# A change to a kernel

A Trainium2 kernel in raw Bass. Each change is traced through the code before it is run; then its result is given, and at the end why.

## The inputs

From the reference program:

~~~python
D_MODEL = 1024
BATCH = 1
SEQ = 1024
DEPTH = 1
DEC_BATCH = 8
DEC_SEQ = 1
PAST_LEN = 8192
PAGE_SIZE = 128
CHUNK = 128
A_WIDTH = D_MODEL
A_HEADS = 8
A_HEAD_DIM = A_WIDTH // A_HEADS
B_WIDTH = D_MODEL
B_GROUPS = 8
CONV_W = 3
FFN_HIDDEN = ((8 * D_MODEL // 3 + 255) // 256) * 256
EPS = 1e-6
IN_COLS = 2 * A_WIDTH + 3 * B_WIDTH + 2 * D_MODEL
SPLITS = (A_WIDTH, 2 * A_WIDTH, 2 * A_WIDTH + B_WIDTH, 2 * A_WIDTH + 2 * B_WIDTH,
          2 * A_WIDTH + 3 * B_WIDTH, 2 * A_WIDTH + 3 * B_WIDTH + D_MODEL)
kernel_name = "hybrid_sgu_shortconv_decoder_step"
_drawn_inputs = setup_inputs
def setup_inputs(seed: int = 0) -> dict:
    key = jax.random.key(seed)
    ks = jax.random.split(key, 24)
    f32 = jnp.float32
    nrm = lambda k, shape, s: (jax.random.normal(k, shape, f32) * s)
    gain = lambda k, shape: (1.0 + 0.05 * jax.random.normal(k, shape, f32))
    return {
        "x_prompt": nrm(ks[0], (BATCH, SEQ, D_MODEL), 1.0),
        "x_sample": nrm(ks[1], (DEC_BATCH, DEC_SEQ, D_MODEL), 1.0),
        "state_conv": nrm(ks[2], (DEPTH, DEC_BATCH, CONV_W - 1, B_WIDTH), 0.5),
        "mix_pre_g": gain(ks[3], (DEPTH, D_MODEL)),
        "mix_post_g": gain(ks[4], (DEPTH, D_MODEL)),
        "w_in": nrm(ks[5], (DEPTH, D_MODEL, IN_COLS), D_MODEL ** -0.5),
        "sgu_ln_g": gain(ks[6], (DEPTH, A_WIDTH)),
        "sgu_ln_b": nrm(ks[7], (DEPTH, A_WIDTH), 0.02),
        "w_s": nrm(ks[8], (DEPTH, A_HEADS, CHUNK, CHUNK), CHUNK ** -0.5),
        "b_s": 1.0 + nrm(ks[9], (DEPTH, A_HEADS, CHUNK), 0.1),
        "conv_w": nrm(ks[10], (DEPTH, CONV_W, B_WIDTH), CONV_W ** -0.5),
        "w_a_out": nrm(ks[11], (DEPTH, A_WIDTH, D_MODEL), A_WIDTH ** -0.5),
        "w_b_out": nrm(ks[12], (DEPTH, B_WIDTH, D_MODEL), B_WIDTH ** -0.5),
        "w_o": nrm(ks[13], (DEPTH, D_MODEL, D_MODEL), D_MODEL ** -0.5),
        "ffn_pre_g": gain(ks[14], (DEPTH, D_MODEL)),
        "ffn_post_g": gain(ks[15], (DEPTH, D_MODEL)),
        "w_gate": nrm(ks[16], (DEPTH, D_MODEL, FFN_HIDDEN), D_MODEL ** -0.5),
        "w_up": nrm(ks[17], (DEPTH, D_MODEL, FFN_HIDDEN), D_MODEL ** -0.5),
        "w_down": nrm(ks[18], (DEPTH, FFN_HIDDEN, D_MODEL), FFN_HIDDEN ** -0.5),
    }
def setup_inputs(seed=0):
    import zlib
    import numpy as np
    out = dict(_drawn_inputs(seed))
    spreads = {}
    factors = {'sgu_ln_b': 2.875}
    for name, (base, spread) in spreads.items():
        noise = np.random.default_rng([zlib.crc32(name.encode()), seed]).standard_normal(out[name].shape)
        drawn = base * np.exp(spread * noise) if base else spread * noise
        out[name] = __import__('jax').numpy.asarray(drawn.astype(out[name].dtype))
    for name, factor in factors.items():
        out[name] = (out[name] * factor).astype(out[name].dtype)
    return out
~~~

## The kernel

This version passes the check below. Parts that the changes do not touch are left out, as marked.

~~~python
from contextlib import ExitStack
import numpy as np
import concourse.bass as bass
from concourse import mybir
D = 1024
SEQ = 1024
NS = 8
KT = D // 128
FFN = 2816
EPS = 1e-6
SEED = float(0x5F3759DF - (1 << 22) - (1 << 30))
CS = 258
CP = 260
TOK = 4 * CS
MP = KT // 2
J = FFN // 256
COL_U, COL_V, COL_B, COL_C, COL_X, COL_RA, COL_RB = (i * D for i in range(7))
X, Y, Z, W = 0, 1, 2, 3
PBANK = [Z, W, Y, X, Z, Y, X]
PLAIN_BANK = [Z, W, Y, X]
# ... lines 21 to 34 left out
B_U, B_C, B_RA, B_RB, B_A, B_B, B_F = 0, 4, 16, 20, 24, 28, 32
# ... lines 36 to 38 left out
B_D = B_F + 2 * J
B_END = B_D + 3 * MP
# ... lines 41 to 44 left out
both, only = slice(0, 2), (slice(0, 1), slice(1, 2))
RUNS = [(b, both) for b in range(B_F)]
# ... lines 47 to 49 left out
R_LAST = len(RUNS) - 2
BASE, FIRST_RUN, LAST_RUN, SIDX = [0], {}, {}, []
for r, (b, _) in enumerate(RUNS):
    BASE.append(BASE[-1] + (4 if b in QORDER else 7))
    FIRST_RUN.setdefault(b, r)
    LAST_RUN[b] = r
    SIDX.append((SIDX[-1] if SIDX else 0) + (b not in QORDER))
# ... lines 57 to 66 left out
LOADS = [STAGE[:b + 1].count(STAGE[b]) for b in range(B_END)]
def done(run, i):
    return BASE[run] + i + 1
def used(b, pos):
    run = LAST_RUN[b]
    if b not in QORDER:
        return done(run, pos)
    return done(run, max(i for i, n in enumerate(QORDER[b]) if n // 2 == pos // 2))
def places(b):
    if b == B_UP0:
        return [3, 4, 5, 6]
    return [0, 1, 2, 3] if b in QORDER else list(range(7)) if b > B_UP0 else TURNED
def freed(b, pos):
    place = places(b)[pos]
    if b == B_F + 2:
        return used(B_UP0, place - 3) if place >= 3 else done(FIRST_RUN[B_F], 0)
    if b - 1 in QORDER and place >= 4:
        return BASE[FIRST_RUN[b - 1]]
# ... lines 85 to 90 stand in the diff
def ht_set(j):
    return (1, 0)[j] if j < 2 else j
def h_order(mp):
    return QORDER[B_B] if mp == 0 else (0, 3, 1, 2)
def slots_of(b):
    return SLOTS_A if b < B_B else SLOTS_M if b < B_F else SLOTS_B if b < B_D else SLOTS_D[(b - B_D) // MP]
def quarter_slot(b, q):
    return SLOT_A[q] if b < B_B else SLOT_M[q] if b < B_F else q + 4
# ... lines 99 to 110 left out
def build(nc, x_prompt, x_sample, state_conv, mix_pre_g, mix_post_g, w_in, sgu_ln_g, sgu_ln_b, w_s,
# ... lines 112 to 115 left out
    MUL, ADD, SUB = ALU.mult, ALU.add, ALU.subtract
    AX = mybir.AxisListType.X
# ... lines 118 to 125 left out
    with ctx:
        def sem(name):
            return ctx.enter_context(nc.semaphore(name))
# ... lines 129 to 165 left out
        s_a = at("s_a", sa_at, [128, 2, CS])
        s_bc = at("s_bc", sb_at, [128, 2, 2, CS])
        s_b, s_c = s_bc[:, 0], s_bc[:, 1]
# ... lines 169 to 196 left out
        ps = ctx.enter_context(nc.psum_tensor("ps", [128, 8, 512], f32))
        def reg(r, gs):
            return ps[:, 2 * r + gs.start:2 * r + gs.stop, 0:CS]
        def slot(s, part, gs=both, kp=slice(0, MP)):
            return tp[:, s, part, gs, kp, 0:CS]
        def slot_f(s, part, gs=both, kp=slice(0, MP)):
# ... lines 203 to 205 left out
        def slot_v(s, part, gs=both, kp=slice(0, MP)):
# ... lines 207 to 296 left out
        prod_done = sem("prod_done")
        s1_done, u1_done, u2_done, u3_done = sem("s1_done"), sem("u1_done"), sem("u2_done"), sem("u3_done")
        c11_done, c22_done, c12_done, c21_done = sem("c11_done"), sem("c22_done"), sem("c12_done"), sem("c21_done")
# ... lines 300 to 313 left out
        gate_in, h_ready = [sem(f"gate_in{n}") for n in range(4)], sem("h_ready")
        h_hi, h_lo = sem("h_hi"), sem("h_lo")
        o_in = [sem(f"o_in{m}") for m in range(KT)]
        o_hi, o_lo = sem("o_hi"), sem("o_lo")
        o_full, o_sq, o_scaled, o_packed = sem("o_full"), sem("o_sq"), sem("o_scaled"), sem("o_packed")
        post_in, pre2_in = sem("post_in"), sem("pre2_in")
        res_in, x1_saved = [sem("res_in0"), sem("res_in1")], sem("x1_saved")
        x1_done, x1_sq, x1n_ready, x1n_turned, x1n_kept = sem("x1_done"), sem("x1_sq"), sem("x1n_ready"), sem("x1n_turned"), sem("x1n_kept")
        f_hi, f_lo, ft_sum, ft_hi, ft_lo = sem("f_hi"), sem("f_lo"), sem("ft_sum"), sem("ft_hi"), sem("ft_lo")
# ... lines 323 to 329 stand in the diff
        y_out, y_packed, y_rooted, y_scaled, y_pool = sem("y_out"), sem("y_packed"), sem("y_rooted"), sem("y_scaled"), sem("y_pool")
        block = ctx.enter_context(nc.Block())
        def rows_of(t):
            return 128 if t < 8 else NS
        @block.tensor
        def _(pe):
            def three(outs, w_h, w_l, x_h, x_l, first, last):
                ins = None
                for n, (w, x) in enumerate(((w_h, x_h), (w_h, x_l), (w_l, x_h))):
                    for o, xc in zip(outs, x):
                        ins = pe.matmul(o, w, xc, start=first and n == 0, stop=last and n == 2)
# ... lines 341 to 368 left out
            def wv_products(i, x, w, k, first, last):
                for n in range(2):
                    ins = pe.matmul(ps[0:rows_of(V_TILES[i]), 2 * (i % 2) + n, :], x, w[:, k, 512 * n:512 * n + 512], start=first, stop=last)
# ... lines 372 to 443 left out
            def half(r, i, pair, ready=None):
# ... lines 445 to 447 left out
                for a in range(2):
                    pos = 2 * (n // 2) + a
                    pe.wait_ge(w_lo, lo_at(b, pos))
                    if ready:
                        pe.wait_ge(*ready(2 * a + n % 2))
# ... lines 453 to 458 left out
                ins.then_inc(prod_done, 1)
            def bank_free(r, pair):
                b = RUNS[r][0]
                if b in QORDER:
                    if b in BY_ACT:
                        pe.wait_ge(pl_act, PL_ACT[r] + PLAIN_BANK.index(pair) + 1)
                    else:
                        pe.wait_ge(pl_dve, PL_DVE[r] + PLAIN_BANK.index(pair) + 1)
                else:
                    pe.wait_ge({Z: u2_done, W: c22_done, Y: c12_done, X: c21_done}[pair], SIDX[r])
            def product(r, p):
                b, gs = RUNS[r]
# ... lines 471 to 476 stand in the diff
                    pe.wait_ge(u1_done, SIDX[r])
                elif RUNS[r - 1][0] != b:
                    bank_free(r - 1, PBANK[p])
                pair, s = PBANK[p], slots_of(b)[p]
                outs = [ps[:, 2 * pair + c, 0:CS] for c in range(gs.start, gs.stop)]
                w_h, w_l = w_ring(b, p)
                for kp in range(kps(b)):
                    ins = three(outs, w_h[:, kp], w_l[:, kp],
                                *([tp[:, s, part, n, kp, 0:CS] for n in range(gs.start, gs.stop)] for part in range(2)),
                                kp == 0, kp == kps(b) - 1)
                ins.then_inc(prod_done, 1)
            pe.wait_ge(smp_spread, 8)
            pe.wait_ge(v_gelu, 8)
            half(0, 0, Y)
            pe.wait_ge(v_gelu, 9)
            half(0, 1, X)
            pe.wait_ge(bias_ready, 1)
            pe.wait_ge(v_norm, 9)
            mix(0, Z)
            half(0, 2, W)
            pe.wait_ge(mix_out, 1)
            half(0, 3, Z)
            pe.wait_ge(pl_act, 2)
            mix(1, Y)
            mix(2, X)
            pe.wait_ge(pl_act, 4)
            half(1, 0, Z)
            pe.wait_ge(mix_out, 3)
            mix(3, X)
            half(1, 1, W)
            pe.wait_ge(mix_out, 2)
            half(1, 2, Y)
            pe.wait_ge(pl_act, 5)
            mix(4, Z)
            pe.wait_ge(mix_out, 4)
            half(1, 3, X)
            pe.wait_ge(pl_act, 6)
            mix(5, W)
            for r in (2, 3):
                for p in range(7):
# ... lines 517 to 521 left out
                    if r == 2 and p == 5:
                        pe.wait_ge(u2_done, 1)
                        mix(6, Z)
                        pe.wait_ge(c22_done, 1)
                        mix(7, W)
            for r in range(B_C, B_A):
                for p in range(7):
# ... lines 529 to 531 left out
                    if r == B_RA + 1 and p == 5:
                        pe.wait_ge(tail_ready, KT)
                        pe.wait_ge(c22_done, SIDX[r])
                        pe.transpose(ps[0:(2 + NS) * KT, 2 * W, 0:128], tail[:, :, :].rearrange("p j m -> p (j m)"), ident[:, :]) \
# ... lines 536 to 580 left out
            for j, k in enumerate(O_LOADS):
                for i, pair in ((0, Z), (1, Y)):
# ... lines 583 to 585 left out
            for i in range(2, 9):
                if i == 2:
                    bank_free(B_F - 1, X)
                    bank_free(B_F - 1, W)
                    pe.wait_ge(o_packed, 17)
                elif i == 3:
# ... lines 592 to 599 left out
            r = FIRST_RUN[B_F]
            for i in range(4):
                if i == 0:
                    pe.wait_ge(o_scaled, 7)
                elif i == 1:
# ... lines 605 to 618 left out
            for r in range(r + 4, R_LAST):
                b = RUNS[r][0]
                for p in range(7):
                    if b == B_F + 2 and p in (1, 3, 4, 6):
                        pe.wait_ge(ft_lo, (1, 3, 4, 6).index(p) + 1)
                    if b in (B_D, B_D + MP, B_D + 2 * MP):
                        pe.wait_ge(t_lo, 7 * ((b - B_D) // MP) + p + 1)
# ... lines 626 to 654 left out
            for p in range(7):
                product(R_LAST, p)
            for p in range(7):
                product(R_LAST + 1, p)
                if p == 3:
                    pe.wait_ge(c22_done, SIDX[R_LAST])
                    y_total(0)
            pe.wait_ge(c21_done, SIDX[R_LAST])
            for n, u in enumerate(Y_ORDER):
                if n == 4:
                    y_total(1)
                for v in (2 * n, 2 * n + 1):
                    if 3 <= v < 6:
                        pe.wait_ge((u2_done, c12_done, c21_done)[v - 3], SIDX[R_LAST + 1])
                    turn_y(v, u)
        @block.sync
        def _(sp):
# ... lines 672 to 681 left out
            def load(b):
                if b < B_C:
                    src = columns(w_in[0], COL_U + 256 * b)
                elif b < B_RA:
                    src = columns(w_in[0], (COL_C, COL_X, COL_B)[(b - B_C) % 3] + 256 * ((b - B_C) // 3))
                elif b < B_A:
                    src = columns(w_in[0], (COL_RA, COL_RB)[(b - B_RA) // MP] + 256 * (b % MP))
                elif b < B_F:
                    src = columns((w_a_out, w_b_out)[(b - B_A) // MP][0], 256 * (b % MP))
                elif b < B_D:
                    src = columns((w_gate, w_up)[(b - B_F) % 2][0], 256 * ((b - B_F) // 2))
                else:
                    src = columns(w_down[0], 256 * ((b - B_D) % MP), 2 * K_FIRST[(b - B_D) // MP], 2 * kps(b))
# ... lines 695 to 701 left out
                elif b == B_F + 3:
                    sp.wait_ge(x1n_ready, 9)
                    sp.wait_ge(x1_saved, 16 * 9)
                elif b >= 2:
# ... lines 706 to 760 left out
            def bt_load(t):
                sp.wait_ge(ht_saved[t], 16 * MP)
                sp.wait_ge(prod_done, done(B_B - 1, 3 + t))
                sp.dma_start(slot_f(SLOT_M[4 + t], 1), bt_dram[t]).then_inc(total_in[t], 16)
            def gate_load(b, parts=None):
                for i, n in enumerate(parts or (QORDER[b - 1] if b - 1 in QORDER else SPILL)):
                    if b == B_A:
                        sp.wait_ge(q_saved[n], 16 * 3 * MP)
                    elif b - 1 in QORDER:
# ... lines 770 to 788 left out
            for b in range(B_A, B_F):
                if b == B_A + 1:
                    sp.wait_ge(prod_done, BASE[B_A + 1])
# ... lines 792 to 794 left out
                if b == B_B - 1:
                    for i, n in enumerate((3, 0, 2)):
                        sp.wait_ge(prod_done, done(b, i))
# ... lines 798 to 800 left out
            def o_load(m):
                if m == 0:
                    sp.wait_ge(w_lo, HI_AT[B_F - 1])
                else:
                    sp.wait_ge(prod_done, done(B_F - 1, {2: 1, 1: 3, 3: 4, 4: 4, 5: 5, 6: 6, 7: 6}[m]))
# ... lines 806 to 850 left out
            def operand_load(n, src, counted, s, free):
                kp = kps(B_D + MP * n)
                sp.wait_ge(prod_done, free)
# ... lines 854 to 863 left out
            EARLY = (B_D - 5, B_D + 1, B_D + MP + 1)
            for b in range(B_F + 2, B_END):
                last = b + 1 in (B_D, B_D + MP, B_D + 2 * MP)
                if b + 2 < B_END:
                    load(b + 2)
                r, j, n = LAST_RUN[b], (b - B_F) // 2, (b + 1 - B_D) // MP
                spills = b < B_D and (b - B_F) % 2
                if last:
                    total_load(n, 1, done(r, 0))
                    row_load(n, 2, done(r, 1))
                if spills:
                    spill_hidden(j, 0)
                if last:
                    total_load(n, 3, done(r, 2))
                    total_load(n, 4, done(r, 3))
                if spills:
                    spill_hidden(j, 1)
                if last:
                    row_load(n, 5, done(r, 4))
                if spills:
                    spill_hidden(j, 2)
                if last:
                    total_load(n, 6, done(r, 5))
# ... lines 887 to 896 left out
                if b in EARLY:
                    n = EARLY.index(b)
                    row_load(n, 0, BASE[LAST_RUN[(B_UP0, B_D - 1, B_D + MP - 1)[n]] + 1])
# ... lines 900 to 906 left out
            def y_store(v):
# ... lines 908 to 914 left out
                else:
                    b, gg, cols = y_tile(u)
                    first = 256 * (2 * gg + b) + cols.start
                    dst, rows = y_prompt[0, first:first + 128, columns], 128
                sp.dma_start(dst, y_rows[u][0:rows, columns]).then_inc(y_out, 16)
            sp.wait_ge(prod_done, BASE[FIRST_RUN[B_D + 2 * MP]])
# ... lines 921 to 926 left out
            sp.wait_ge(prod_done, done(R_LAST, 2))
            x1_load(6)
            x1_load(7)
            sp.wait_ge(prod_done, done(R_LAST, 5))
# ... lines 931 to 938 left out
        def _(pool):
# ... lines 940 to 945 left out
            for part, (smp, ready) in enumerate(((smp_hi, xn_hi_done), (smp_lo, xn_lo_done))):
                pool.wait_ge(ready, 1)
# ... lines 948 to 977 left out
            for part, ready in enumerate((h_hi, h_lo)):
                pool.wait_ge(ready, 16)
# ... lines 980 to 985 left out
            def sum_square(e):
                if e not in FIRST_SQUARES:
# ... lines 988 to 993 left out
                    pool.tensor_tensor(total, total, ysq(n % 2)[:, gs], ADD).then_inc(y_added, 1)
            for b in range(B_F + 2, B_END):
                if b > B_D + 2 * MP:
                    e = 4 * (b - 1 - B_D - 2 * MP)
# ... lines 998 to 1019 left out
            for v in range(0, 18, 3):
# ... lines 1021 to 1027 left out
                pool.tensor_tensor(y, y, y_tmp[v // 3 % 2][0:rows, :], ADD).then_inc(y_pool, 1)
# ... lines 1029 to 1049 left out
        def _(act):
# ... lines 1051 to 1068 left out
            def hi(b, p):
# ... lines 1070 to 1073 left out
                elif b in QORDER or p in (0, 2, 6):
# ... lines 1075 to 1083 left out
                elif b and b != B_F:
                    act.wait_ge(prod_done, freed(b, p))
                act.activation(w_ring(b, p, kp)[0], src, ACT.Copy).then_inc(w_hi, 1)
            def prepare(b, first=0, last=7):
                for p in range(first, min(last, 4 if b in QORDER else 7)):
                    hi(b, p)
            def s1(r):
                gs = RUNS[r][1]
                act.wait_ge(prod_done, done(r, 0))
                if SIDX[r] > 1:
                    act.wait_ge(c21_done, SIDX[r] - 1)
                act.activation(s_a[:, gs], reg(Z, gs), ACT.Copy).then_inc(s1_done, 1)
# ... lines 1096 to 1125 left out
            def u_plain(r, i, bank):
                act.wait_ge(prod_done, done(r, i))
                if 4 * r + i >= 2:
                    act.wait_ge(u_prod, 4 * r + i - 1)
                act.activation(q[:, i % 2], reg(bank, both), ACT.Gelu_apprx_tanh).then_inc(pl_act, 1)
            def u_gelu(n, ready, r):
                act.wait_ge(ready, SIDX[r])
                act.activation(q[:, n], q[:, n], ACT.Gelu_apprx_tanh).then_inc(u_act, 1)
            act.wait_ge(vs_out, 16)
            u_plain(0, 0, Y)
            u_plain(0, 1, X)
            prepare(1, 0, 2)
            u_plain(0, 2, W)
            tx_split(0)
            u_plain(0, 3, Z)
            prepare(1, 2)
            tx_split(1)
            u_plain(1, 0, Z)
            prepare(2, 0, 1)
            tx_split(2)
            u_plain(1, 1, W)
            prepare(2, 1, 3)
            u_plain(1, 2, Y)
            prepare(2, 3, 5)
            tx_split(3)
            u_plain(1, 3, X)
            prepare(2, 5)
            for r in range(2, B_C):
                s1(r)
                prepare(r + 1, 0, 2)
                u_gelu(0, c11_done, r)
                prepare(r + 1, 2, 4)
                u_gelu(1, c22_done, r)
                prepare(r + 1, 4, 5)
                u_gelu(0, c12_done, r)
                prepare(r + 1, 5)
                u_gelu(1, c21_done, r)
# ... lines 1163 to 1165 left out
            def a_split(n):
# ... lines 1167 to 1169 left out
                else:
                    act.wait_ge(prod_done, done(B_A - 1, {0: 0, 2: 2, 3: 5}[n]))
# ... lines 1172 to 1174 left out
            def gate(n, ready, r):
                act.wait_ge(ready, SIDX[r])
# ... lines 1177 to 1182 left out
            for r in range(B_RA, B_A):
# ... lines 1184 to 1192 left out
                gate(0, c11_done, r)
# ... lines 1194 to 1200 left out
                gate(3, c22_done, r)
                if not last:
                    prepare(r + 1, 5, 6)
                if r == B_RA + 1:
                    act.wait_ge(tail_turned, 1)
                    act.wait_ge(b_ready, 4 * MP)
                    act.activation(tail_out[:, :], ps[0:(2 + NS) * KT, 2 * W, 0:128], ACT.Copy).then_inc(tail_copied, 1)
# ... lines 1208 to 1212 left out
                gate(1, c12_done, r)
# ... lines 1214 to 1218 left out
                gate(2, c21_done, r)
# ... lines 1220 to 1243 left out
            def h_split(mp, i):
                n = h_order(mp)[i]
                act.wait_ge(h_ready, 4 * mp + i + 1)
                act.wait_ge(prod_done, done(B_F - 1, mp - 1) if mp else done(B_B, 1))
# ... lines 1248 to 1304 left out
            def x1n_keep(i):
                t = O_TILES[i]
                act.wait_ge(x1n_turned, i + 1)
                first, second = x1n_banks(i)
                if t == 8:
                    rows = bank_pair(first, NS).rearrange("p k (g b i) -> p b g k i", g=2, b=2)
# ... lines 1311 to 1313 left out
                else:
                    b, gg, off = home(t)
                    dst = g[:, :, b, gg, off:off + 128]
                    if second == first + 1:
                        ins = act.activation(dst, bank_pair(first), ACT.Copy)
                    else:
                        for n, bank in enumerate((first, second)):
# ... lines 1321 to 1329 left out
            def silu_plain(r, i):
                n, gs = QORDER[B_F][i], RUNS[r][1]
                act.wait_ge(prod_done, done(r, i))
                act.activation(q[:, n, gs], reg(PLAIN_BANK[i], gs), ACT.Silu).then_inc(pl_act, 1)
# ... lines 1334 to 1364 left out
            r = FIRST_RUN[B_F]
# ... lines 1366 to 1389 left out
            def silu(n, ready, r):
                act.wait_ge(ready, SIDX[r])
                act.activation(q[:, n], q[:, n], ACT.Silu).then_inc(silu_ready, 1)
            def t_split(n, p):
                s, ks = SLOTS_D[n][p], slice(0, kps(B_D + MP * n))
# ... lines 1395 to 1410 left out
            for j in range(1, J):
                b = B_F + 2 * j
                r = FIRST_RUN[b]
# ... lines 1414 to 1417 left out
                silu(0, c11_done, r)
                prepare(b + 1, 2, 5)
                silu(3, c22_done, r)
                prepare(b + 1, 5, 6)
                silu(1, c12_done, r)
                prepare(b + 1, 6)
                silu(2, c21_done, r)
                if j < J - 1:
                    s1(r + 1)
                    prepare(b + 2)
                else:
                    t_begin(0, r + 1, b + 2)
            def sq_gain(e):
                m, b, gs = y_event(e)
# ... lines 1432 to 1438 stand in the diff
                    dst = ysq(n % 2)
                    if n >= 2:
                        act.wait_ge(y_added, n - 1)
                act.activation(dst[:, gs], g[:, m, b, gs], ACT.Square).then_inc(y_sq, 1)
                if e != 18:
                    gain(e)
            def gain(e):
                m, b, gs = y_event(e)
                act.activation(g[:, m, b, gs], g[:, m, b, gs], ACT.Copy, scale=par[:, P_OUT + m:P_OUT + m + 1]).then_inc(y_gained, 1)
            for b in range(B_D, B_END - 1):
                r, (kb, mp) = FIRST_RUN[b], divmod(b - B_D, MP)
# ... lines 1450 to 1482 left out
            s1(R_LAST)
# ... lines 1484 to 1486 left out
            s1(R_LAST + 1)
# ... lines 1488 to 1500 left out
        def _(dve):
# ... lines 1502 to 1506 left out
            def rsqrt(y, less_half, t):
                link(dve.tensor_scalar(y.bitcast(i32), less_half.bitcast(i32), -0.5, SEED, MUL, ADD))
                for _ in range(3):
                    newton(y, less_half, t)
            def newton(y, less_half, t):
                link(dve.tensor_scalar(t, y, y, less_half, MUL, MUL))
                link(dve.tensor_scalar(y, t, 1.5, y, ADD, MUL))
            def row_root(i):
# ... lines 1515 to 1517 left out
                link(dve.tensor_scalar(a, small[0:rows, i:i + 1], -0.5 / D, -0.5 * EPS, MUL, ADD))
# ... lines 1519 to 1538 left out
            def v_layer_norm(i):
# ... lines 1540 to 1546 left out
                link(dve.tensor_scalar(a, small[0:rows, 37:38], EPS, -0.5, ADD, MUL))
# ... lines 1548 to 1561 left out
            for i in range(9):
# ... lines 1563 to 1568 left out
                if i == 0:
# ... lines 1570 to 1572 left out
                    dve.tensor_tensor(v_smp[0:NS, :], v_smp[0:NS, :], ln_b[0:NS, :], ADD).then_inc(vs_ready, 1)
                if i == 7:
# ... lines 1575 to 1580 left out
                    dve.tensor_tensor(mix_s[:, :, :], mix_s[:, :, :], mix_b[:, :, 0:1].to_broadcast((128, KT, NS)), ADD).then_inc(const_copied, 1)
            def tx_total(n):
                x_q0, x_q1, x_q2, x_q3, t1, t2, t3, t4 = SLOT_A
                q1, q3 = slot_f(t3, 1), slot_f(t3, 0)
                if n == 0:
                    dve.tensor_tensor(q1, slot_v(x_q1, 0), slot_v(x_q1, 1), ADD)
                    link(dve.tensor_tensor(q3, slot_v(x_q3, 0), slot_v(x_q3, 1), ADD))
                    link(dve.tensor_tensor(slot_f(t1, 1), q1, slot_v(x_q0, 0), SUB))
                    ins = dve.tensor_tensor(slot_f(t1, 1), slot_f(t1, 1), slot_v(x_q0, 1), SUB)
                elif n == 1:
                    dve.wait_ge(tx_sum, 1)
                    ins = dve.tensor_tensor(slot_f(t2, 1), q3, slot_f(t1, 1), SUB)
                elif n == 2:
                    ins = dve.tensor_tensor(slot_f(t3, 1), q3, q1, SUB)
                else:
                    dve.wait_ge(tx_sum, 2)
                    link(dve.tensor_tensor(slot_f(t4, 1), slot_v(x_q2, 0), slot_f(t2, 1), SUB))
                    ins = dve.tensor_tensor(slot_f(t4, 1), slot_f(t4, 1), slot_v(x_q2, 1), ADD)
# ... lines 1599 to 1603 left out
            def sums(b, i):
# ... lines 1605 to 1607 left out
                dve.wait_ge(prod_done, freed(b, p))
# ... lines 1609 to 1611 left out
                if i == 0:
                    ins = dve.tensor_tensor(out, a21, a22, ADD)
                elif i == 1:
                    dve.wait_ge(s_sum, SUM_BASE[b] + 1)
                    ins = dve.tensor_tensor(out, ring(ring_f, b, 1, kp), a11, SUB)
                elif i == 2:
# ... lines 1618 to 1622 left out
            def c11(r, dst):
                gs = RUNS[r][1]
                dve.wait_ge(prod_done, done(r, 2))
                dve.wait_ge(s1_done, SIDX[r])
                dve.tensor_tensor(dst, reg(Y, gs), s_a[:, gs], ADD).then_inc(c11_done, 1)
            def u1(r):
                gs = RUNS[r][1]
                dve.wait_ge(prod_done, done(r, 3))
                dve.wait_ge(c11_done, SIDX[r])
                dve.tensor_tensor(s_a[:, gs], reg(X, gs), s_a[:, gs], ADD).then_inc(u1_done, 1)
            def u3(r, dst):
                gs = RUNS[r][1]
                dve.wait_ge(u1_done, SIDX[r])
                dve.tensor_tensor(dst, reg(W, gs), s_a[:, gs], ADD).then_inc(u3_done, 1)
            def u2(r):
                gs = RUNS[r][1]
                dve.wait_ge(prod_done, done(r, 4))
                dve.wait_ge(u3_done, SIDX[r])
                dve.tensor_tensor(s_a[:, gs], reg(Z, gs), s_a[:, gs], ADD).then_inc(u2_done, 1)
            def c22(r, dst):
                gs = RUNS[r][1]
                dve.wait_ge(u2_done, SIDX[r])
                dve.tensor_tensor(dst, reg(W, gs), s_a[:, gs], ADD).then_inc(c22_done, 1)
            def c12(r, dst):
                gs = RUNS[r][1]
                dve.wait_ge(u3_done, SIDX[r])
                dve.wait_ge(prod_done, done(r, 5))
                dve.tensor_tensor(dst, reg(Y, gs), dst, ADD).then_inc(c12_done, 1)
            def c21(r, dst):
                gs = RUNS[r][1]
                dve.wait_ge(prod_done, done(r, 6))
                dve.tensor_tensor(dst, reg(X, gs), s_a[:, gs], ADD).then_inc(c21_done, 1)
            def mix_evict(m, r):
                heads = gv[:, :, 128 * m:128 * m + 128]
                dve.wait_ge(mixed, m + 1)
                dve.scalar_tensor_tensor(heads, bank_pair(2 * r), par[:, P_LN + m:P_LN + m + 1],
                                         mix_b[:, m:m + 1, :].to_broadcast((128, 8, 128)), MUL, ADD).then_inc(mix_out, 1)
# ... lines 1660 to 1675 left out
            dve.tensor_tensor(mix_b[:, :, :], mix_b[:, :, :], bank_pair(4), ADD).then_inc(bias_ready, 1)
            tx_total(0)
            dve.wait_ge(bias_ready, 1)
            mix_evict(0, Z)
# ... lines 1680 to 1683 left out
            mix_evict(1, Y)
            mix_evict(2, X)
# ... lines 1686 to 1688 left out
            mix_evict(3, X)
# ... lines 1690 to 1694 left out
            mix_evict(4, Z)
# ... lines 1696 to 1699 left out
            mix_evict(5, W)
# ... lines 1701 to 1703 left out
            for r in range(2, B_C):
# ... lines 1705 to 1707 left out
                c11(r, q[:, 0])
# ... lines 1709 to 1712 left out
                u3(r, q[:, 0])
                sums(r + 1, 1)
                u2(r)
                c22(r, q[:, 1])
# ... lines 1717 to 1719 left out
                c12(r, q[:, 0])
                sums(r + 1, 3)
                if r == 2:
                    mix_evict(6, Z)
                    mix_evict(7, W)
# ... lines 1725 to 1727 left out
                c21(r, q[:, 1])
                dve.wait_ge(u_act, at_r + 4)
                u_product(2 * r + 1, 0, q[:, 1])
            def middle(r, nb, dst):
                u1(r)
                u3(r, dst)
                sums(nb, 1)
                u2(r)
            def c_run(r, mp):
# ... lines 1737 to 1742 left out
                c11(r, q[:, 0])
                middle(r, r + 1, q[:, 1])
                c22(r, q[:, 3])
                sums(r + 1, 2)
                c12(r, q[:, 1])
                sums(r + 1, 3)
                c21(r, q[:, 2])
# ... lines 1750 to 1754 left out
            def conv(mp, a, taps):
# ... lines 1756 to 1762 left out
                for k in taps:
                    tap = par[:, P_CONV + KT * k + m:P_CONV + KT * k + m + 1]
                    rows = c_in[:, a, k:k + SEQ].rearrange("p (g b t) -> p g b t", g=2, b=2)
                    if k:
                        dve.wait_ge(conv_step, 3 * m + k)
                        for gg in range(2):
                            dve.scalar_tensor_tensor(out_s[:, gg], smp[k][:, gg], tap, out_s[:, gg], MUL, ADD)
                            ins = dve.scalar_tensor_tensor(out[:, gg], rows[:, gg], tap, out[:, gg], MUL, ADD)
# ... lines 1771 to 1775 left out
            def x_run(r, mp):
# ... lines 1777 to 1780 left out
                c11(r, s_b[:, :])
                dve.wait_ge(c11_done, SIDX[r])
                cx_product(2 * mp, 0, 0, s_b, 0).then_inc(cx_done, 1)
                middle(r, r + 1, s_c[:, :])
                dve.wait_ge(cx_done, 4 * mp + 1)
                c22(r, s_b[:, :])
                sums(r + 1, 2)
                dve.wait_ge(c22_done, SIDX[r])
                cx_product(2 * mp + 1, 1, 1, s_b, 3).then_inc(cx_done, 1)
                c12(r, s_c[:, :])
                sums(r + 1, 3)
                dve.wait_ge(c12_done, SIDX[r])
                cx_product(2 * mp, 0, 1, s_c, 1).then_inc(cx_done, 1)
                conv(mp, 0, (0,))
                c21(r, s_b[:, :])
                dve.wait_ge(c21_done, SIDX[r])
                cx_product(2 * mp + 1, 1, 0, s_b, 2).then_inc(cx_done, 1)
            def b_run(r, mp):
                conv(mp, 0, (1, 2))
                sums(r + 1, 0)
                c11(r, s_b[:, :])
                dve.wait_ge(conv_step, 6 * mp + 3)
                dve.wait_ge(c11_done, SIDX[r])
                dve.tensor_tensor(q[:, 0], s_b[:, :], q[:, 0], MUL).then_inc(b_ready, 1)
                u1(r)
                u3(r, s_c[:, :])
# ... lines 1807 to 1812 left out
                c22(r, s_b[:, :])
                sums(r + 1, 2)
                dve.wait_ge(c22_done, SIDX[r])
                dve.tensor_tensor(q[:, 3], s_b[:, :], q[:, 3], MUL).then_inc(b_ready, 1)
                c12(r, s_c[:, :])
                sums(r + 1, 3)
                dve.wait_ge(c12_done, SIDX[r])
                dve.tensor_tensor(q[:, 1], s_c[:, :], q[:, 1], MUL).then_inc(b_ready, 1)
                dve.wait_ge(b_ready, 4 * mp + 2)
                c21(r, s_b[:, :])
                dve.wait_ge(c21_done, SIDX[r])
                dve.tensor_tensor(q[:, 2], s_b[:, :], q[:, 2], MUL).then_inc(b_ready, 1)
# ... lines 1825 to 1850 left out
            def at_total(n):
                dve.wait_ge(prod_done, done(B_A - 1, (1, 3, 4, 6)[n]))
# ... lines 1853 to 1864 left out
            for n, r in enumerate(range(B_RA, B_A)):
# ... lines 1866 to 1874 left out
                c11(r, q[:, 0])
# ... lines 1876 to 1878 left out
                u3(r, q[:, 1])
# ... lines 1880 to 1885 left out
                c22(r, q[:, 3])
                sums(r + 1, 2)
                c12(r, q[:, 1])
                sums(r + 1, 3)
                c21(r, q[:, 2])
            def a_plain(i):
                n = QORDER[B_A][i]
                dve.wait_ge(prod_done, done(B_A, i))
# ... lines 1894 to 1896 left out
                dve.tensor_tensor(g[:, n // 2, n % 2], reg(PLAIN_BANK[i], both), q[:, n], MUL).then_inc(pl_dve, 1)
            def a_gate(r, n, src, ready):
                mp = r - B_A
                dve.wait_ge(ready, SIDX[r])
# ... lines 1901 to 1926 left out
            for r in range(B_A + 1, B_B):
# ... lines 1928 to 1932 left out
                c11(r, s_b[:, :])
                a_gate(r, 0, s_b[:, :], c11_done)
                u1(r)
                u3(r, s_c[:, :])
# ... lines 1937 to 1941 left out
                c22(r, s_b[:, :])
                sums(r + 1, 2)
                a_gate(r, 3, s_b[:, :], c22_done)
                c12(r, s_c[:, :])
                sums(r + 1, 3)
                a_gate(r, 1, s_c[:, :], c12_done)
# ... lines 1948 to 1950 left out
                c21(r, s_b[:, :])
                a_gate(r, 2, s_b[:, :], c21_done)
                if r == B_A + 1:
                    b_rest(0)
                elif last:
# ... lines 1956 to 1962 left out
            for i, n in enumerate(QORDER[B_B]):
                part, tmp = g[:, n // 2, n % 2], (s_b, s_c)[i % 2]
                dve.wait_ge(prod_done, done(B_B, i))
# ... lines 1966 to 1968 left out
                dve.tensor_tensor(tmp, reg(PLAIN_BANK[i], both), q[:, n], MUL).then_inc(pl_dve, 1)
                dve.wait_ge(pl_dve, PL_DVE[B_B] + i + 1)
                dve.tensor_tensor(part, part, tmp, ADD).then_inc(h_ready, 1)
                sums(B_B + 1, i)
                bt_rest(i)
            def b_gate(r, i, src, ready):
                mp, n = r - B_B, (0, 3, 1, 2)[i]
                part = g[:, 2 * mp + n // 2, n % 2]
                dve.wait_ge(ready, SIDX[r])
# ... lines 1978 to 1980 left out
                dve.tensor_tensor(part, part, src, ADD).then_inc(h_ready, 1)
            for mp, r in enumerate(range(B_B + 1, B_F), 1):
# ... lines 1983 to 1988 left out
                c11(r, s_b[:, :])
                b_gate(r, 0, s_b[:, :], c11_done)
                u1(r)
                u3(r, s_c[:, :])
# ... lines 1993 to 1996 left out
                elif last:
# ... lines 1998 to 2001 left out
                c22(r, s_b[:, :])
                sums(r + 1, 2)
                b_gate(r, 1, s_b[:, :], c22_done)
# ... lines 2005 to 2007 left out
                c12(r, s_c[:, :])
                sums(r + 1, 3)
                b_gate(r, 2, s_c[:, :], c12_done)
# ... lines 2011 to 2014 left out
                c21(r, s_b[:, :])
                b_gate(r, 3, s_b[:, :], c21_done)
            for step in range(12, 16):
                h_rest(step)
            def o_root(i, col, ready):
# ... lines 2020 to 2022 left out
                dve.wait_ge(ready, 2 * i + 1)
                dve.tensor_scalar(a, small[0:rows, col:col + 1], -0.5 / D, -0.5 * EPS, MUL, ADD)
                dve.wait_ge(ready, 2 * i + 2)
# ... lines 2026 to 2028 left out
            def x1(i):
# ... lines 2030 to 2038 left out
                dve.tensor_tensor(sums, sums, on_rows[0:rows], ADD).then_inc(x1_done, 1)
# ... lines 2040 to 2055 left out
            def o_fold(i):
# ... lines 2057 to 2061 left out
                dve.tensor_tensor(whole, whole, low, ADD).then_inc(o_packed, 1)
            for i in range(9):
# ... lines 2064 to 2066 left out
                elif i == 5:
# ... lines 2068 to 2071 left out
            def up_plain(r, i):
                n, gs = QORDER[B_UP0][i], RUNS[r][1]
                dve.wait_ge(prod_done, done(r, i))
                dve.wait_ge(pl_act, PL_ACT[r - 1] + i + 1)
                dve.tensor_tensor(q[:, n, gs], reg(PLAIN_BANK[i], gs), q[:, n, gs], MUL).then_inc(pl_dve, 1)
            def ft_total(n):
# ... lines 2078 to 2080 left out
                elif n == 1:
                    dve.wait_ge(ft_sum, 1)
                    ins = dve.tensor_tensor(slot_f(1, 1), x1n_both(1, 1), slot_f(0, 1), SUB)
                elif n == 2:
                    dve.wait_ge(prod_done, done(LAST_RUN[B_F], 3))
# ... lines 2086 to 2093 left out
            r = FIRST_RUN[B_F]
# ... lines 2095 to 2116 left out
            def t_rest(n, p):
                s, ks = SLOTS_D[n][p], slice(0, kps(B_D + MP * n))
# ... lines 2119 to 2128 left out
            for j in range(1, J):
                b = B_F + 2 * j
                r = FIRST_RUN[b]
# ... lines 2132 to 2137 left out
                c11(r, q[:, 0])
                middle(r, b + 1, q[:, 1])
                c22(r, q[:, 3])
                sums(b + 1, 2)
                c12(r, q[:, 1])
                sums(b + 1, 3)
                c21(r, q[:, 2])
# ... lines 2145 to 2148 left out
                def hidden(n, i, ready):
                    dve.wait_ge(silu_ready, 4 * (j - 1) + 1 + i)
                    dve.wait_ge(ready, SIDX[r + 1])
# ... lines 2152 to 2161 left out
                c11(r + 1, hq[:, 0])
                hidden(0, 0, c11_done)
# ... lines 2164 to 2166 left out
                u3(r + 1, hq[:, 1])
# ... lines 2168 to 2171 left out
                c22(r + 1, hq[:, 3])
                sums(b + 2, 2)
                hidden(3, 1, c22_done)
                if last:
                    t_rest(0, 2)
                c12(r + 1, hq[:, 1])
                sums(b + 2, 3)
                hidden(1, 2, c12_done)
                if last:
                    t_rest(0, 3)
                c21(r + 1, hq[:, 2])
                dve.wait_ge(hid_ready, 4 * (j - 1) + 3)
                hidden_total(j, 0, hq)
                hidden(2, 3, c21_done)
                if last:
                    t_rest(0, 4)
                hidden_total(j, 2, hq)
# ... lines 2189 to 2214 stand in the diff
                if n is not None:
                    t_rest(n, 1)
# ... lines 2217 to 2239 stand in the diff
                dve.wait_ge(y_root, n + 1)
                dve.tensor_scalar(base, total, -0.5 / D, -0.5 * EPS, MUL, ADD)
                link(dve.reciprocal(inv_y, sq))
                link(dve.tensor_tensor(tmp, inv_y, inv_y, MUL))
                link(dve.tensor_tensor(tmp, tmp, base, MUL))
                dve.scalar_tensor_tensor(inv_y, tmp, 1.5, inv_y, ADD, MUL).then_inc(y_rooted, 1)
                dve.wait_ge(y_rooted, n + 1)
            def y_unit(v):
# ... lines 2248 to 2252 left out
                dve.scalar_tensor_tensor(y, ps[0:rows, y_bank(v), :], y_scale_of(u), y, MUL, ADD).then_inc(y_done, 1)
            for b in range(B_D, B_D + MP):
                r, m, mp = FIRST_RUN[b], 2 * (b - B_D), b - B_D
# ... lines 2256 to 2261 left out
                elif mp == 1:
                    for n in range(4):
                        dve.wait_ge(ht_saved[n], 16 * (MP + J))
                c11(r, g[:, m, 0])
# ... lines 2266 to 2270 left out
                u3(r, g[:, m, 1])
# ... lines 2272 to 2279 left out
                c22(r, g[:, m + 1, 1])
                sums(b + 1, 2)
                if mp == MP - 1:
                    t_rest(1, 2)
                c12(r, g[:, m, 1])
                sums(b + 1, 3)
                if mp == MP - 1:
                    t_rest(1, 3)
                if mp == 0:
# ... lines 2289 to 2300 stand in the diff
                if v % 3:
                    y_unit(v)
_INS = ["x_prompt", "x_sample", "state_conv", "mix_pre_g", "mix_post_g", "w_in", "sgu_ln_g", "sgu_ln_b", "w_s", "b_s",
        "conv_w", "w_a_out", "w_b_out", "w_o", "ffn_pre_g", "ffn_post_g", "w_gate", "w_up", "w_down"]
_OUTS = [("y_prompt", (1, SEQ, D)), ("y_sample", (NS, 1, D)), ("conv_prompt", (1, 1, 2, D)),
         ("conv_sample", (1, NS, 2, D)), ("v_sample", (1, NS, 1, D))]
def kernel(**inputs):
    import concourse.bacc as bacc
    from concourse.bass_utils import run_bass_kernel_spmd as run
# ... lines 2310 to 2318 left out
    r = run(nc, [arrays], core_ids=[0])
    return tuple(r.results[0]["out_" + name] for name, _ in _OUTS)
~~~

## The check

Each version is built for the chip and then run in the instruction-level simulator with its race detector on. The run must end, and the outputs must be finite and agree with the reference within bounds. A version can fail by a data race, a semaphore race, a deadlock, NaN or inf, wrong values, a read of memory that it has not written, or a refusal by the build. The simulator fills memory that was never written with NaN and refuses most reads of bytes that still belong to an earlier tile. The race detector takes semaphore waits and drains, with what follows from them, as order. Queue order serves between TensorE's matmuls and transposes, except in the row-tile case below; on another engine it does not order a compute instruction's write after an earlier compute instruction's read, whatever the distance. It also counts as data races, when nothing orders them, two engines on one PSUM bank and 32-partition quadrant, reads included; two matmuls from different row tiles of one tiling mode into one bank and quadrant; and two Pool instructions in which different Q7 cores both read or both write the same 16 partitions, the cores being counted from each operand's start partition. A wait on an engine's compute instruction covers its earlier compute instructions. Most reads of SBUF or PSUM bytes last written under another tensor's name are refused, padding included.

## Change 1, to the kernel above

~~~diff
--- before.py
+++ after.py
@@ -85,6 +85,8 @@
     return used(b - 1, places(b - 1).index(place))
 def lo_at(b, pos):
     return HI_AT[b] + 1 + (pos if b in QORDER else LO_ORDER.index(pos))
+def parts_of(r):
+    return 4 * (r - FIRST_RUN[B_D + MP])
 def kps(b):
     n = max(b - B_D, 0) // MP
     return K_FIRST[n + 1] - K_FIRST[n] if b >= B_D else MP
@@ -323,7 +325,7 @@
         silu_ready, hid_ready = sem("silu_ready"), sem("hid_ready")
         hid_saved = [sem(f"hid_saved{n}") for n in range(4)]
         first_in, ht_ready, ht_saved = sem("first_in"), sem("ht_ready"), [sem(f"ht_saved{t}") for t in range(4)]
-        d_tmp, d_acc = sem("d_tmp"), sem("d_acc")
+        d_part = sem("d_part")
         y_sq, y_gained, y_added, y_sum, y_root = sem("y_sq"), sem("y_gained"), sem("y_added"), sem("y_sum"), sem("y_root")
         pre_first = sem("pre_first")
         x1_in, y_turned, y_done = [sem("x1_in0"), sem("x1_in1"), sem("x1_in2")], sem("y_turned"), sem("y_done")
@@ -471,6 +473,8 @@
                 pe.wait_ge(w_lo, lo_at(b, p))
                 if p == 4:
                     pe.wait_ge(s1_done, SIDX[r])
+                    if b >= B_D + MP:
+                        pe.wait_ge(d_part, parts_of(r) + 1)
                 elif p == 5:
                     pe.wait_ge(c11_done, SIDX[r])
                 elif p == 6:
@@ -1432,7 +1436,8 @@
                 n = squares_before(e)
                 if e < 4:
                     act.wait_ge(hid_ready, 4 * (J - 1))
-                act.wait_ge(d_acc, e + 1)
+                run = FIRST_RUN[B_D + 2 * MP + e // 4] if e < 12 else R_LAST + (e - 12) // 4
+                act.wait_ge((c11_done, c22_done, c12_done, c21_done)[e % 4], SIDX[run])
                 if e in FIRST_SQUARES:
                     dst = ysum(b)
                 else:
@@ -2189,26 +2194,30 @@
                 hidden_total(j, 1, hq)
                 dve.wait_ge(hid_ready, 4 * j)
                 hidden_total(j, 3, hq)
-            def gather(m, b, src, gs, ready):
-                dve.tensor_tensor(g[:, m, b, gs], g[:, m, b, gs], src[:, gs], ADD).then_inc(ready, 1)
-            def down_rest(r, ready, count, n=None, first=None):
+            def down_rest(r, n=None, first=None):
                 b, gs = RUNS[r]
-                m = 2 * ((b - B_D) % MP)
+                m, parts = 2 * ((b - B_D) % MP), parts_of(r)
                 nb = b + 1 if r < R_LAST else None
+                c_11, c_12, c_21, c_22 = (g[:, m + a, c, gs] for a, c in ((0, 0), (0, 1), (1, 0), (1, 1)))
                 if first is not None:
                     t_rest(first, 4)
+                dve.wait_ge(prod_done, done(r, 0))
+                dve.tensor_tensor(c_11, reg(Z, gs), c_11, ADD).then_inc(d_part, 1)
                 sums(nb, 0)
                 if n is not None:
                     t_rest(n, 0)
-                if count:
-                    dve.wait_ge(ready, count)
-                c11(r, s_b[:, gs])
-                dve.wait_ge(c11_done, SIDX[r])
-                gather(m, 0, s_b, gs, ready)
+                dve.wait_ge(prod_done, done(r, 1))
+                dve.tensor_tensor(c_12, reg(W, gs), c_12, ADD).then_inc(d_part, 1)
+                dve.wait_ge(prod_done, done(r, 2))
+                dve.wait_ge(d_part, parts + 1)
+                dve.tensor_tensor(c_11, reg(Y, gs), c_11, ADD).then_inc(c11_done, 1)
                 if first is not None:
                     t_rest(first, 5)
+                dve.wait_ge(s1_done, SIDX[r])
                 u1(r)
-                u3(r, s_c[:, gs])
+                dve.wait_ge(d_part, parts + 2)
+                dve.wait_ge(u1_done, SIDX[r])
+                dve.tensor_tensor(c_12, c_12, s_a[:, gs], ADD).then_inc(u3_done, 1)
                 sums(nb, 1)
                 if first is not None:
                     t_rest(first, 6)
@@ -2217,23 +2226,23 @@
                 if r > R_LAST:
                     y_root_of(0)
                 u2(r)
-                dve.wait_ge(ready, count + 1)
-                c22(r, s_b[:, gs])
+                dve.wait_ge(u2_done, SIDX[r])
+                dve.tensor_tensor(c_22, c_22, s_a[:, gs], ADD).then_inc(d_part, 1)
                 sums(nb, 2)
-                dve.wait_ge(c22_done, SIDX[r])
-                gather(m + 1, 1, s_b, gs, ready)
+                dve.wait_ge(d_part, parts + 3)
+                dve.tensor_tensor(c_22, reg(W, gs), c_22, ADD).then_inc(c22_done, 1)
                 if n is not None:
                     t_rest(n, 2)
-                c12(r, s_c[:, gs])
+                dve.tensor_tensor(c_21, c_21, s_a[:, gs], ADD).then_inc(d_part, 1)
+                dve.wait_ge(prod_done, done(r, 5))
+                dve.wait_ge(u3_done, SIDX[r])
+                dve.tensor_tensor(c_12, reg(Y, gs), c_12, ADD).then_inc(c12_done, 1)
                 sums(nb, 3)
-                dve.wait_ge(c12_done, SIDX[r])
-                gather(m, 1, s_c, gs, ready)
                 if n is not None:
                     t_rest(n, 3)
-                dve.wait_ge(ready, count + 2)
-                c21(r, s_b[:, gs])
-                dve.wait_ge(c21_done, SIDX[r])
-                gather(m + 1, 0, s_b, gs, ready)
+                dve.wait_ge(prod_done, done(r, 6))
+                dve.wait_ge(d_part, parts + 4)
+                dve.tensor_tensor(c_21, reg(X, gs), c_21, ADD).then_inc(c21_done, 1)
             def y_root_of(n):
                 base, sq, inv_y, tmp = y_small(n)
                 total = ps[:, 6 + n, 0:4 + n]
@@ -2289,12 +2298,11 @@
                     dve.wait_ge(hid_saved[2], 16 * J)
                 c21(r, g[:, m + 1, 0])
             for i in range(MP):
-                down_rest(FIRST_RUN[B_D + MP + i], d_tmp, 4 * i, 2 if i == MP - 1 else None, None if i else 1)
-            dve.wait_ge(d_tmp, 4 * MP)
+                down_rest(FIRST_RUN[B_D + MP + i], 2 if i == MP - 1 else None, None if i else 1)
             for i in range(MP - 1):
-                down_rest(FIRST_RUN[B_D + 2 * MP + i], d_acc, 4 * i, None, None if i else 2)
-            down_rest(R_LAST, d_acc, 12)
-            down_rest(R_LAST + 1, d_acc, 16)
+                down_rest(FIRST_RUN[B_D + 2 * MP + i], None, None if i else 2)
+            down_rest(R_LAST)
+            down_rest(R_LAST + 1)
             for v in range(18):
                 if v == 8:
                     y_root_of(1)
~~~

### Trace

1. The hunks in order.
- `parts_of(r)` is new: 4 × (r − FIRST_RUN[B_D+MP]), the count of `d_part` before run r.
- Semaphores `d_tmp` and `d_acc` give way to `d_part`.
- `product`, p == 4: a new wait `d_part >= parts_of(r)+1` for b ≥ B_D+MP.
- `sq_gain` on ScalarE: the wait on `d_acc` becomes a wait on c11/c22/c12/c21_done at `SIDX[run]`.
- `gather` goes. `down_rest` adds straight into four `g` blocks and newly reads banks Z and W early. `s_b` and `s_c` leave it.
- The second half of `down_rest` changes likewise for c_22, c_21 and c_12.
- The callers lose `ready` and `count`, and `dve.wait_ge(d_tmp, 4 * MP)` goes.

2. Numbers. MP = 4, J = 11, B_D = 54, B_D+MP = 58, B_END = 66. `down_rest` runs for b = 58..61, 62..64, then R_LAST and R_LAST+1, whose b is set in lines left out; `R_LAST = len(RUNS) - 2` and `range(B_D, B_END - 1)` fit b = 65 split by `gs`. With consecutive runs, parts = 0, 4, 8, 12, 16, 20, 24, 28, 32. Each call increments `d_part` four times (c_11, c_12, c_22, c_21), so the counts match. All increments come from VectorE, and no wait asks for a count that the same call issues later.

3. Values. PBANK gives P0→Z, P1→W, P2→Y, P3→X, P4→Z, P5→Y, P6→X. Old: C11 = P2+P0. `u1`: s_a = P0+P3. `u3`: P1+s_a, plus P5 in `c12`. `u2`: s_a += P4. C22 = P1+s_a, C21 = P6+s_a. New: c_11 += P0, += P2. c_12 += P1, += s_a (before `u2`), += P5. c_22 += s_a (after `u2`), += P1. c_21 += s_a, += P6. Blocks: (m,0), (m,1), (m+1,0), (m+1,1) agree with the old `gather` calls. Only the order of rounding differs; the dtype of `g` is left out.

4. Operands. Each new instruction has at most one PSUM input, and the SBUF pairs `g`/`s_a` were the shape of the old `gather` with `s_b[:, gs]`. The `g` blocks are written first by the b = 54..57 loop through `c11(r, g[:, m, 0])` and its kin.

5. The new read of Z, `dve.tensor_tensor(c_11, reg(Z, gs), c_11, ADD)`. Is it ordered against TensorE? It waits `done(r, 0)`, and product 4 waits `d_part >= parts+1` before it overwrites Z. That side is closed.

6. Who else touches Z after product 0? ScalarE's `s1(r)`: `act.wait_ge(prod_done, done(r, 0))`, `act.wait_ge(c21_done, SIDX[r] - 1)`, then `act.activation(s_a[:, gs], reg(Z, gs), ACT.Copy)`. It reads banks 2Z + gs on all 128 partitions, the very banks of the new VectorE read.

7. Does anything order the two reads? Take r = FIRST_RUN[58]. On VectorE, the lines before the Z read are the previous run's `c21`, `t_rest(1, 4)` and the wait on `done(r, 0)`. The wait `s1_done >= SIDX[r]` comes only later, just before `u1(r)`. Could `done(r, 0)` carry s1(r)? No: s1(r) itself waits for that count. On ScalarE, s1(r) waits for `c21_done >= SIDX[r]-1`, the VectorE instruction before the Z read, and the diff adds no `d_part` wait to `s1`. Both reads are released by the same two events.

8. Could a left-out line close it? The body of `t_rest` and ScalarE's lines 1450 to 1482 are left out, so the runs with `first` set (b = 58, 62) cannot be settled. For b = 59, `first` is None: the order on VectorE is the c21 add of run 58, the wait on `done(r, 0)`, the Z read, with nothing between. `s1_done` must reach SIDX[r] for every run because `u1` and product 4 need it, so s1(r) runs. The unchanged lines cannot name `d_part`, which is new. Any wait before s1(r) on a later VectorE result of run r: `sums(nb, 0)` follows the Z read, and a `prepare` for nb issued before s1(r) would cover it, but the printed pattern is `s1(r + 1)` then `prepare(b + 2)`. At R_LAST and R_LAST+1 there is no next block to prepare. The printed lines leave the two reads unordered. The Trainium skill, page "PSUM — Partial Sum Buffer", states that a ScalarE read and a VectorE read of one bank and quadrant collide, and the check counts this as a data race, reads included. In the old code VectorE first touched Z in `u2`, behind `c11`'s wait on `s1_done`.

9. R_LAST+1 and R_LAST use different `gs`, hence different banks; each still has its own pair of reads on bank 2Z+gs.

10. The early read of W waits `done(r, 1)`. W is next written by product 1 of the next run, behind `bank_free` on `c22_done`, which follows this read on VectorE and so covers it. The banks of `turn_y` are left out; `y_total(0)` waits `c22_done >= SIDX[R_LAST]` as before.

11. Y and X. Product 5 waits `c11_done`, now posted by the second c_11 add, which reads Y. The next run's Y and X writes wait `c12_done` and `c21_done`, posted by the reads of those banks.

12. `s_a` reuse. `u2` overwrites `s_a` after `dve.wait_ge(u3_done, SIDX[r])`, and `u3_done` is posted by the c_12 add that reads it. s1(r+1) waits `c21_done`, which covers the c_22 and c_21 reads. `u1` writes `s_a` after the new `s1_done` wait.

13. Read after write on `g`. Within a call each second add waits on `d_part` or `u3_done`. Across runs, block m = 6 of b = 61 is reread at b = 65; the waits on `d_part` in b = 62 cover all earlier VectorE work, so the lost `d_tmp` wait is not needed. For b = 57 to 58 the blocks differ (m = 6 against m = 0). R_LAST+1 touches the other `gs`.

14. `sq_gain`. e = 0..11 map to b = 62..64, e = 12..15 to R_LAST, e = 16..19 to R_LAST+1. The order c11, c22, c12, c21 is that of the old `gather` calls, and each semaphore is posted by the last add into its block. No cycle: these waits point at VectorE instructions that sit no later than the old `d_acc` increments sat.

15. Weighing. Values, counts and bank reuse against TensorE hold, and no deadlock shows. The one fault is the pair of steps 6 to 8: VectorE's new read of Z beside ScalarE's copy in `s1`, with no semaphore between them, present on every schedule. The forecast is a data race on PSUM bank Z, at b = 58 or at the latest b = 59.

Verdict before the run: it fails with a data race (chance of passing: 6 in 100).

### Result

The version failed with a data race.

~~~text
PsumBankConflict: PSUM bank conflict (core 0): Activation READ(ps) and the earlier DVE READ(ps) both use PSUM bank 4, partitions 0-31, and nothing orders them: the earlier instruction is DVE instruction #1336 and engine Activation is only synchronized with DVE instructions through #1334.
Prior Instruction I-21222 : DVE TensorTensor wait:S[prod_done]>=397 out=[dt.float32@g_62_set:[[8256, 128], [1, 516]]] in=[dt.float32@ps_set+2048:[[4096, 128], [512, 2], [1, 258]], dt.float32@g_62_set:[[8256, 128], [1, 516]]] op=AluOpType.add  update:S[d_part]++1
Current Instruction I-17515 : ACT Activation wait:S[c21_done]>=52 out=[dt.float32@s_a_78_set:[[516, 128], [1, 516]]] in=[dt.float32@ps_set+2048:[[4096, 128], [512, 2], [1, 258]], 0, 1, 0] func=ActivationFunctionType.Copy  update:S[s1_done]++1
~~~

## Trying a fix

Steps 6 to 8 found this: bank 4 is Z, `prod_done` 397 is `done(r, 0)` of block 58, and `s1` waits only for `c21_done` 52, the run before. A repair can order both reads; `down_rest` already waits for `s1_done`, only too late.

~~~diff
--- before.py
+++ after.py
@@ -2203,4 +2203,5 @@
                     t_rest(first, 4)
                 dve.wait_ge(prod_done, done(r, 0))
+                dve.wait_ge(s1_done, SIDX[r])
                 dve.tensor_tensor(c_11, reg(Z, gs), c_11, ADD).then_inc(d_part, 1)
                 sums(nb, 0)
@@ -2214,5 +2215,4 @@
                 if first is not None:
                     t_rest(first, 5)
-                dve.wait_ge(s1_done, SIDX[r])
                 u1(r)
                 dve.wait_ge(d_part, parts + 2)
~~~

VectorE now reads Z only after ScalarE's copy has posted `s1_done`, in every call of `down_rest`; `u1` stays covered because the wait precedes it. No count changes. The new risk is a deadlock, if a left-out ScalarE line before `s1(r)` waits for `sums(nb, 0)` or `t_rest(n, 0)`; the printed order, `s1` before `prepare`, makes that unlikely. A second hidden fault is possible, but the remaining bank and block reuse appears covered. Chance of passing: 86 in 100.

The patched version passed the check.

The run confirms that waiting for `s1_done` before the Z read cures the race; the patched version was not run on a chip. "waits only for `c21_done` 52" is false: `s1` also has `act.wait_ge(prod_done, done(r, 0))`. Naming block 58 rests on left-out lines of `RUNS`. VectorE's Z read and the `sums(nb, 0)` after it now stand behind `s1`. For the runs of `down_rest`, a `d_part` wait in `s1` would order the pair the other way; that was not run.

## Why change 1 failed

The deciding rule is the check's: two engines on one PSUM bank and quadrant race, reads included, unless something orders them. The Trainium skill, page "PSUM — Partial Sum Buffer", agrees. In the passing kernel's `down_rest`, VectorE's first read of Z in a run was in `u2`, behind the wait `dve.wait_ge(s1_done, SIDX[r])` in `c11`.

On a chip the fault can show if the two reads overlap in time: by that page, overlapping ScalarE and VectorE reads raise `PSUM_COLLISION` (status 1004) and mostly return wrong data; not run on a chip.

The trace in hindsight. Steps 6 and 7 decided it and hold: both reads of Z, the late `s1_done` wait and the absent ordering match the message. Step 7's "the same two events" is inexact at block 58: `t_rest(1, 4)` also precedes the Z read on VectorE, and its waits are left out. Steps 10 and 11 speak too generally of the next run: if R_LAST and R_LAST+1 share a block, `elif RUNS[r - 1][0] != b` skips `bank_free` between them, and the different `gs` keeps their banks apart. The trace named no second fault, and the run of the patched version showed none.

The result settles step 8's doubt: the failing run has m = 0, so `first` is set, and the left-out `t_rest` and ScalarE lines do not order the pair; likely b = 58. It also shows `g` as float32, left open in step 3.

Step 2 inferred b = 65 for R_LAST, step 10 left the banks of `turn_y` open, and step 14 assumed the mapping of `y_event`; all rest on left-out lines. The patched version keeps that code and passes the simulator check, which settles nothing about the chip.

To carry over. When a change adds or advances an engine's access to a PSUM bank, list every other engine that touches the same 32-partition quadrant of that bank in the same window, readers included, and find what orders them. A wait on the same producer orders each reader after the matmul, not against the other reader.
